# A change to a kernel

A Trainium2 kernel in raw Bass. Each change is traced through the code before it is run; then its result is given, and at the end why.

## The inputs

From the reference program:

~~~python
D_MODEL = 1024
BATCH = 1
SEQ = 512
DEPTH = 2
GRID_W = 64
CTX_LEN = 256
EPS = 1e-6
ROPE_BASE = 10000.0
Q_BLOCK = 128
NEG_INF = -1e30
A_HEADS = 4
A_NOPE = 128
A_ROPE = 64
A_V = 128
A_Q_RANK = 256
A_KV_RANK = 128
B_HEADS = 8
B_KV_HEADS = 2
B_HD = 64
WINDOW = 128
C_HEADS = 4
C_DK = 64
C_DV = 128
C_DECAY_RANK = 16
C_DECAY_TEMP = 16.0
C_CHUNK = 64
D_HEADS = 4
D_KV_HEADS = 2
D_HD = 128
N_BRANCH = 4
BRANCH_W = 512
D_FF = 4 * D_MODEL
A_COLS = A_Q_RANK + A_KV_RANK + A_ROPE
B_COLS = (B_HEADS + 2 * B_KV_HEADS) * B_HD
C_COLS = 2 * C_HEADS * C_DK + 2 * C_HEADS * C_DV + 2 * C_DECAY_RANK
D_COLS = (D_HEADS + 2 * D_KV_HEADS) * D_HD
GATE_COLS = N_BRANCH * D_MODEL
IN_SPLITS = (A_COLS, B_COLS, C_COLS, D_COLS, GATE_COLS)
IN_COLS = A_COLS + B_COLS + C_COLS + D_COLS + GATE_COLS
kernel_name = 'hybrid_parallel_mixer_flow_block'
_drawn_inputs = setup_inputs
def setup_inputs(seed: int = 0) -> dict:
    key = jax.random.key(seed)
    ks = jax.random.split(key, 24)
    f32 = jnp.float32
    L, D = DEPTH, D_MODEL
    def nrm(k, shape, scale):
        return jax.random.normal(k, shape, f32) * scale
    def gain(k, shape):
        return 1.0 + 0.05 * jax.random.normal(k, shape, f32)
    return {
        'x': nrm(ks[0], (BATCH, SEQ, D), 1.0),
        'c': nrm(ks[1], (BATCH, D), 1.0),
        'ctx': nrm(ks[2], (BATCH, CTX_LEN, D), 1.0),
        'c_ctx': nrm(ks[3], (D,), 1.0),
        'ada_w': nrm(ks[4], (L, D, 6 * D), 0.5 * D ** -0.5),
        'ada_b': nrm(ks[5], (L, 6 * D), 0.01),
        'norm1_w': gain(ks[6], (L, D)),
        'norm2_w': gain(ks[7], (L, D)),
        'w_in': nrm(ks[8], (L, D, IN_COLS), D ** -0.5),
        'mla_q_norm_w': gain(ks[9], (L, A_Q_RANK)),
        'mla_w_uq': nrm(ks[10], (L, A_Q_RANK, A_HEADS * (A_NOPE + A_ROPE)), A_Q_RANK ** -0.5),
        'mla_kv_norm_w': gain(ks[11], (L, A_KV_RANK)),
        'mla_w_ukv': nrm(ks[12], (L, A_KV_RANK, A_HEADS * (A_NOPE + A_V)), A_KV_RANK ** -0.5),
        'swa_sink': nrm(ks[13], (L, B_HEADS), 1.0),
        'gla_w_decay': nrm(ks[14], (L, 2, C_DECAY_RANK, C_HEADS * C_DK), C_DECAY_RANK ** -0.5),
        'gla_b_decay': nrm(ks[15], (L, 2, C_HEADS * C_DK), 0.01),
        'gla_norm_w': gain(ks[16], (L, C_DV)),
        'gqa_q_norm_w': gain(ks[17], (L, D_HD)),
        'gqa_k_norm_w': gain(ks[18], (L, D_HD)),
        'w_branch': nrm(ks[19], (L, N_BRANCH, BRANCH_W, D), BRANCH_W ** -0.5),
        'w_o': nrm(ks[20], (L, D, D), D ** -0.5),
        'mlp_w1': nrm(ks[21], (L, D, D_FF), D ** -0.5),
        'mlp_w2': nrm(ks[22], (L, D_FF, D), D_FF ** -0.5),
        'final_norm_w': gain(ks[23], (D,)),
    }
def setup_inputs(seed=0):
    import zlib
    import numpy as np
    out = dict(_drawn_inputs(seed))
    spreads = {}
    factors = {'norm1_w': 3.5,
     'mla_q_norm_w': 8.0,
     'mla_kv_norm_w': 8.0,
     'swa_sink': 64.0,
     'gla_b_decay': 8.0,
     'gla_norm_w': 7.152,
     'gqa_q_norm_w': 8.0,
     'gqa_k_norm_w': 8.0}
    for name, (base, spread) in spreads.items():
        noise = np.random.default_rng([zlib.crc32(name.encode()), seed]).standard_normal(out[name].shape)
        drawn = base * np.exp(spread * noise) if base else spread * noise
        out[name] = __import__('jax').numpy.asarray(drawn.astype(out[name].dtype))
    for name, factor in factors.items():
        out[name] = (out[name] * factor).astype(out[name].dtype)
    return out
~~~

## The kernel

This version passes the check below. Parts that the changes do not touch are left out, as marked.

~~~python
import numpy as np
import concourse.bass as bass
from concourse import mybir
from contextlib import ExitStack, contextmanager
P = 128
D_MODEL, SEQ, CTX, DEPTH, GRID_W = 1024, 512, 256, 2, 64
T = SEQ + CTX
KT = D_MODEL // P
NB, LB = T // P, SEQ // P
EPS, ROPE_BASE, NEG_INF = 1e-6, 10000.0, -1e30
A_HEADS, A_NOPE, A_ROPE, A_V, A_Q_RANK, A_KV_RANK = 4, 128, 64, 128, 256, 128
B_HEADS, B_KV, B_HD, WINDOW = 8, 2, 64, 128
B_GROUP = B_HEADS // B_KV
C_HEADS, C_DK, C_DV, C_RANK, C_TEMP = 4, 64, 128, 16, 16.0
D_HEADS, D_KV, D_HD = 4, 2, 128
N_BRANCH, BRANCH_W, D_FF = 4, 512, 4096
BK = BRANCH_W // P
FF_GROUPS = D_FF // D_MODEL
LEVELS = (64, 32, 16, 8, 4, 2, 1)
# ... lines 20 to 30 left out
ADA_TILES = 6 * D_MODEL // P
ADA_FIRST = 2 * KT
ADA_PER_GROUP = ADA_TILES // (D_FF // D_MODEL)
N_GATE = N_BRANCH * KT
MOD_SHIFT1, MOD_SCALE1, MOD_GATE1, MOD_SHIFT2, MOD_SCALE2, MOD_GATE2 = (KT * n for n in range(6))
PROJ = {
    "C": [("r", h) for h in range(4)] + [("misc", 0), ("q", 0), ("q", 1), ("k", 0), ("k", 1)] + [("v", h) for h in range(4)],
    "A": [("cq", 0), ("cq", 1), ("ckv", 0)],
# ... lines 39 to 44 stand in the diff
COL, N_COLS = {}, 0
for _name, _n in (("ada_b", ADA_TILES), ("norm1", KT), ("norm2", KT), ("final", KT), ("a_q", 2), ("a_kv", 1),
                  ("c_norm", 1), ("d_q", 1), ("d_k", 1), ("c_bias", C_HEADS), ("sink", B_HEADS)):
    COL[_name] = N_COLS
    N_COLS += _n
class Signal:
    def __init__(self, sem, unit=1, half=False, credit=0):
        self.sem, self.unit, self.half, self.credit = sem, unit, half, credit
class Counts:
    def __init__(self, eng):
        self.eng, self.turn, self.jobs, self.rates, self.taken, self.body = eng, None, 0, {}, {}, {}
    def per_turn(self, sig):
        return self.rates.get(sig, self.jobs // 2 if sig.half else self.jobs)
    def next(self, sig, n=1):
        if self.turn is None:
            self.taken[sig] = self.taken.get(sig, 0) + n
            return self.taken[sig] * sig.unit + sig.credit
        self.body[sig] = self.body.get(sig, 0) + n
        first = (self.taken.get(sig, 0) + self.body[sig]) * sig.unit + sig.credit
        return self.turn * (self.per_turn(sig) * sig.unit) + first
    def job_before_last(self, sig):
        done = self.taken.get((sig, "free"), 0)
# ... lines 67 to 73 left out
    def loop(self, turns, jobs, rates={}):
        with self.eng.Fori(0, turns) as turn:
            self.turn, self.jobs, self.rates = turn, jobs, rates
            yield turn
        for key, n in self.body.items():
            sig = key[0] if isinstance(key, tuple) else key
            assert n == self.per_turn(sig), (n, self.per_turn(sig))
            self.taken[key] = self.taken.get(key, 0) + n * turns
        self.turn, self.body = None, {}
# ... lines 83 to 87 left out
    def next(self, slot, sig):
        free = self.last(slot)
        self.declared[sig] = self.declared.get(sig, 0) + 1
        self.held[slot] = (sig.sem, self.declared[sig] + sig.credit)
        return free
    def job_before_last(self, counts, x, sig):
        before = self.declared.get(sig, 0) + sig.credit - 1 + x
# ... lines 95 to 97 left out
        for k, slot in enumerate(last_two):
            self.held[slot] = (sig.sem, self.declared[sig] + sig.credit - 1 + k)
def build(nc, w_ada, w8, w_gate, w_merge, xT, cvec, cols_d, small_d, wdec_d, tabs_d, const_d, glamask_d, winmask_d, out):
# ... lines 101 to 103 left out
    with ctx:
        ROW, N_ROWS = T * 4, 53
# ... lines 106 to 109 left out
        def at(name, shape, dt, offset):
            return nc.alloc_sbuf_tensor_at(name, [P] + shape, dt, offset=arena_at + offset)
        def rows(name, first, n, dt=f32):
            return at(name, [n, T], dt, first * ROW)
        R_X, R_H, R_M, R_Y, R_S = 0, KT, 3 * KT, 4 * KT, 5 * KT
        X = rows("X", R_X, KT)
        Hh, Hl = rows("Hh", R_H, KT, f32r), rows("Hl", R_H + KT, KT, f32r)
# ... lines 117 to 120 left out
        tmp = rows("tmp", R_S, 4)
# ... lines 122 to 124 left out
        qq, kk = rows("qq", R_M, C_HEADS), rows("kk", R_M + C_HEADS, C_HEADS)
        misc = SS[:, 12, :]
        V = rows("V", R_X, 4)
        at_a = (R_S + 4) * ROW
        w_small = at("w_small", [(2 * 6 + 2 * A_HEADS) * P], f32, at_a)
# ... lines 130 to 136 stand in the diff
        for k in range(2):
            raw.append(at(f"raw{k}", [KT, P], f32, offset + k * KT * P * 4))
            wh.append(at(f"wh{k}", [KT, P], f32r, offset + (2 + 2 * k) * KT * P * 4))
            wl.append(at(f"wl{k}", [KT, P], f32r, offset + (3 + 2 * k) * KT * P * 4))
# ... lines 141 to 147 left out
        ada_raw = ada_g_raw
# ... lines 149 to 155 left out
        ident_all, ones = const("ident", [P + 2]), const("ones", [P])
        ident, sel = ident_all[:, 0:P], ident_all[:, P:P + 2]
        cs_wide = const("cs_wide", [KT, 32])
        tab = const("tab", [2 * SEQ + P])
        glamask = const("glamask", [len(LEVELS), P])
        winmask = const("winmask", [2, P])
        mod = const("mod", [ADA_TILES, 2])
        gain1, gain2 = const("gain1", [KT, 2]), const("gain2", [KT, 2])
        cols = const("cols", [2, N_COLS])
        cv, cs = const("cv", [KT * 2]), const("cs", [KT * 2])
# ... lines 166 to 169 left out
        nsink = const("nsink", [B_HEADS])
        cos_t, sin_t, rot_t = tab[:, 0:SEQ], tab[:, SEQ:2 * SEQ], tab[:, 2 * SEQ:2 * SEQ + P]
        slot = [ctx.enter_context(nc.psum_tensor(f"slot{k}", [P, 1024], f32)) for k in range(4)]
# ... lines 173 to 177 left out
        g_kept = nc.dram_tensor("g_kept", [N_GATE, P, T], f32, kind="Internal").ap()
        x_kept = nc.dram_tensor("x_kept", [P, KT, T], f32, kind="Internal").ap()
        def sig(name, **kw):
# ... lines 181 to 187 stand in the diff
        job_done = sig("job_done")
        logits_copied, logits_saved = sig("logits_copied"), sig("logits_saved", unit=16)
        logits_back = [sig(f"logits_back{k}", unit=16) for k in range(2)]
        part_done, ada_g_copied, column_ready, column_read = sig("part_done"), sig("ada_g_copied"), sig("column_ready"), sig("column_read")
        gate_ready, z_read = sig("gate_ready"), sig("z_read")
        ff_read = sig("ff_read", credit=2)
        act_own, dve_own = sig("act_own"), sig("dve_own")
        consts_in, tab_in, small_in = sig("consts_in", unit=16), sig("tab_in", unit=16), sig("small_in", unit=16)
        x_in, x_saved, out_saved = sig("x_in", unit=16), sig("x_saved", unit=16), sig("out_saved", unit=16)
        init_done, cs_ready, silu_e = sig("init_done"), sig("cs_ready"), sig("silu_e")
        nsink_ready = sig("nsink_ready")
        mod_t_ready, mod_done = sig("mod_t_ready"), sig("mod_done")
        mod_read, gain_ready = sig("mod_read"), sig("gain_ready")
        x_squared, part_summed = sig("x_squared"), sig("part_summed")
        squared, sum_done, ln_read, rstd_ready = sig("squared"), sig("sum_done"), sig("ln_read"), sig("rstd_ready")
        scaled, h_high, h_ready, x_updated = sig("scaled"), sig("h_high"), sig("h_ready"), sig("x_updated")
        copied, r_read, tr_done = sig("copied"), sig("r_read"), sig("tr_done")
# ... lines 205 to 220 left out
        def chunks(n):
            return ((0, SEQ), (SEQ, T)) if n == T else ((0, SEQ),)
        def sides(n):
            return ((0, SEQ, 0), (SEQ, T, 1)) if n == T else ((0, SEQ, 0),)
        def col(layer, name, k=0):
# ... lines 226 to 249 left out
            return C_HEADS if branch == "C" else sum(t["last"] for t in attention_tiles(branch, layer))
# ... lines 251 to 259 left out
        def later_steps(branch, layer, hooks):
            n = LATER_GATES[branch]
            steps = [[] for _ in range(hooks)]
            for j in range(n):
                first, end = j * hooks // n, (j + 1) * hooks // n
# ... lines 265 to 286 left out
        VB = at("VB", [NB, P], f32, (R_X + 5) * ROW)
# ... lines 288 to 305 left out
        def output_parts(branch, tile, dst):
            if branch == "B":
                g, n = tile["g"], tile["n"]
                src = values_at[0:B_HD, 0:tile["width"]].rearrange("p (a o s) -> p o a s", o=2, s=P)
                return [(dst[odd * B_HD:(odd + 1) * B_HD, 2 * g:2 * g + 2, n * P:(n + 1) * P], src[:, odd, :, :]) for odd in range(2)]
            return [(dst[:, tile["h"], tile["q0"]:tile["q0"] + tile["width"]], values_at[:, 0:tile["width"]])]
        SIZES = []
        for b in BRANCHES:
            SIZES += [KT] * (N_PROJ[b] + LATER_GATES[b]) + [BK] * KT
        SIZES += [KT] * (KT + 2 * FF_GROUPS * KT)
        N_JOBS = len(SIZES)
        ADA_STEPS = [x for x in range(2 * KT) if x % 4 < 3]
        @block.sync
# ... lines 319 to 329 stand in the diff
                if jobs >= 2:
                    sp.wait_ge(low_done.sem, jobs - 1)
                tile(src, raw, raw_full, jobs % 2, size)
                jobs += 1
# ... lines 334 to 386 left out
        def _(pool):
# ... lines 388 to 397 left out
                    pool.dma_start(tab[:, :], tabs_d[1 if b == "D" else 0]).then_inc(tab_in.sem, 16)
                if b == "A":
                    pool.dma_start(w_small[:, :], small_d[layer]).then_inc(small_in.sem, 16)
# ... lines 401 to 407 stand in the diff
                    pool.wait_ge(x_saved.sem, w.next(x_saved))
                tables("C", layer)
                for b, after in zip(BRANCHES, BRANCHES[1:] + "M"):
                    if b == "C":
                        pool.wait_ge(copied.sem, w.next(copied, COPIES["C"] + (OTHER_COPIES if layer else 0)))
# ... lines 413 to 432 left out
        def _(pe):
            w, slots = Counts(pe), Slots(init_done)
            jobs = [0]
            parts_done = [0]
            def mm(dst, lhsT, rhs, start=True, stop=True):
                return pe.matmul(dst, lhsT, rhs, start=start, stop=stop)
# ... lines 439 to 447 left out
            def job(x_high, x_low, n, release, per_k=None, x=None, modulate=None):
                p = jobs[0] % 2
                pe.wait_ge(low_done.sem, w.next(low_done))
                if x is None:
                    pe.wait_ge(*slots.next(2 * p, release))
                else:
                    pe.wait_ge(release.sem, slots.job_before_last(w, x, release))
                if modulate is not None:
# ... lines 456 to 474 stand in the diff
                    strip = slice(32 * (k % 4), 32 * (k % 4 + 1))
                    last = mm(dst[strip, :], cs_wide[:, k, :], tile[:, k, :], start=k < 4, stop=k >= 4)
                last.then_inc(ada_read.sem, 1)
            def modulation_columns(src, n):
                pe.wait_ge(*slots.next(3, mod_read))
                for t in range(n):
                    last = mm(slot[3][:, 2 * t:2 * t + 2], src[:, t * P:(t + 1) * P], sel)
                last.then_inc(mod_done.sem, 1)
# ... lines 483 to 494 left out
            def later_gate(layer, g, part, first_k, end_k):
# ... lines 496 to 509 left out
                dst, lo, hi = (later[:, 0:SEQ], 0, SEQ) if part == 0 else (later[:, 0:CTX], SEQ, T)
# ... lines 511 to 543 left out
            def decay_logits(h):
                pe.wait_ge(*slots.next("c0" if h else 1, la_read))
                for lo, hi in chunks(T):
                    last = mm(decay_slot(h)[:, lo:hi], tab[64:64 + 2 * C_RANK, h * P:(h + 1) * P], misc[64:64 + 2 * C_RANK, lo:hi])
                last.then_inc(z_done.sem, 1)
            def project(branch, nq):
                plan = PROJ[branch]
                for n in range(len(plan) + 1):
# ... lines 552 to 558 stand in the diff
                        pe.wait_ge(copied.sem, w.next(copied, EARLY_COPIES))
                        pe.wait_ge(tab_in.sem, w.next(tab_in))
                        decay_logits(0)
                    kind, j = plan[n - 1]
                    beside = 1 + 2 * ((n - 1) % 2)
                    if kind == "v":
                        pe.wait_ge(copied.sem, slots.declared[copied] - (n < len(plan)))
# ... lines 566 to 583 left out
                pe.wait_ge(copied.sem, w.next(copied, COPIES["C"] - EARLY_COPIES))
                chain_begins()
                steps = later_steps("C", layer, C_HEADS * (len(LEVELS) + 1))
# ... lines 587 to 715 left out
                    if i > LAG and tiles[i - LAG - 1]["last"]:
# ... lines 717 to 744 left out
            def merge(branch, layer, nq, groups):
# ... lines 746 to 749 left out
                for x in range(KT):
                    p = jobs[0] % 2
                    pe.wait_ge(low_done.sem, w.next(low_done))
                    pe.wait_ge(*slots.next(2 * p, z_read))
                    split_product(slot[2 * p], wh[p], wl[p], Yh, Yl, nq, BK).then_inc(job_done.sem, 1)
                    jobs[0] += 1
# ... lines 756 to 762 stand in the diff
                def group(loop):
                    for x in range(KT):
                        hidden(x, loop)
                    for x in range(KT):
                        back(x, loop)
# ... lines 768 to 771 left out
                slots.after_loop(ff_read, (FF_GROUPS - 2) * 2 * KT, (2 * p, 2 * (1 - p)))
                group("last")
                norm_sum(nq)
                if ada:
# ... lines 776 to 791 stand in the diff
                    project(b, nq)
                    if b == "C":
# ... lines 794 to 799 stand in the diff
                    if b != "C":
                        attention(b, layer)
                    merge(b, layer, nq, outputs(b, layer))
# ... lines 803 to 807 left out
        def _(act):
            w = Counts(act)
            jobs = [0]
            kept = [0]
            def done(ins):
                ins.then_inc(act_own.sem, 1)
                act.wait_ge(act_own.sem, w.next(act_own))
            def high(n, p):
                act.wait_ge(raw_full[p].sem, w.next(raw_full[p]))
                act.activation(wh[p][:, 0:SIZES[n], :], raw[p][:, 0:SIZES[n], :], ACT.Copy).then_inc(high_done.sem, 1)
            def square(k, n):
                if k == 2 or k >= 4:
                    act.wait_ge(part_summed.sem, w.next(part_summed))
# ... lines 821 to 827 stand in the diff
                    square(*square_before)
                act.wait_ge(job_done.sem, w.next(job_done))
                jobs[0] += 1
                return n % 2
            def rsqrt(src, n, dim, rstd, sums_to_take=1):
                act.wait_ge(sum_done.sem, w.next(sum_done, sums_to_take))
                act.activation(rstd[:, 0:n], src[:, 0:n], ACT.Ln, scale=1.0 / dim, bias=epsc[:, 0:1]).then_inc(ln_read.sem, 1)
# ... lines 835 to 839 left out
            def later_out(layer, part):
# ... lines 841 to 847 left out
                dst, src = (logits_out[:, 0:SEQ], later[:, 0:SEQ]) if part == 0 else (logits_out[:, SEQ:T], later[:, 0:CTX])
                act.activation(dst, src, ACT.Copy).then_inc(logits_copied.sem, 1)
                if part == last_part(layer):
                    if layer == 0:
                        g = kept[0]
                        act.activation(mod_g_t[g % 2][:, :], later_ada, ACT.Copy).then_inc(ada_g_copied.sem, 1)
                        if g > 0:
                            act.activation(mod[:, ADA_FIRST + g - 1, :], later_cols, ACT.Copy).then_inc(column_read.sem, 1)
                    kept[0] += 1
            def later_high(more):
# ... lines 858 to 870 stand in the diff
                                            scale=gain[:, k, side:side + 1], bias=mod[:, shift_at + k, side:side + 1]))
                    act.activation(Hh[:, k, 0:n], tmp[:, k % 2, 0:n], ACT.Copy).then_inc(h_high.sem, 1)
            def decays(layer, h):
# ... lines 874 to 876 left out
                act.activation(diff[0][:, 0:T], diff[0][:, 0:T], ACT.Ln, bias=1.0).then_inc(abs_ready.sem, 1)
            def project(branch, layer, nq):
                plan = PROJ[branch]
                def copy_out(n, kind, j, s):
# ... lines 881 to 885 left out
                    elif branch == "C" and kind in "qk":
                        dst, scale = (qq, C_DK ** -0.5) if kind == "q" else (kk, 1.0)
# ... lines 888 to 906 left out
                for n in range(len(plan) + 1):
# ... lines 908 to 918 left out
                    if kind == "v":
                        act.wait_ge(tr_done.sem, w.next(tr_done))
                        dst = VB[:, :, :].rearrange("p a t -> p (a t)") if branch == "B" else V[:, j, :]
# ... lines 922 to 1011 left out
                    if i - 1 > LAG and tiles[i - LAG - 2]["last"]:
# ... lines 1013 to 1038 left out
            def merge(branch, nq):
                act.preload_act_table(ACT.Sigmoid)
                for x in range(KT):
# ... lines 1042 to 1047 left out
                    act.activation(tmp[:, p, 0:nq], logits_in[x % 2][:, 0:nq], ACT.Sigmoid).then_inc(gate_ready.sem, 1)
                    act.wait_ge(job_done.sem, w.next(job_done))
                    jobs[0] += 1
                act.preload_act_table_set(EXP_AND_LN)
                act.wait_ge(z_read.sem, w.next(z_read, 2))
# ... lines 1053 to 1065 stand in the diff
                        if final and x > KT:
                            act.wait_ge(ff_read.sem, w.next(ff_read))
                            square(x - KT - 1, nq)
                        act.wait_ge(job_done.sem, w.next(job_done))
                        if x < KT:
                            act.activation(tmp[:, p, 0:nq], slot[2 * p][:, 0:nq], ACT.Relu).then_inc(relu_ready.sem, 1)
                    if final:
                        act.wait_ge(ff_read.sem, w.next(ff_read))
                        square(KT - 1, nq)
                    else:
                        act.wait_ge(ff_read.sem, w.next(ff_read, KT))
                def high_at(m):
# ... lines 1078 to 1099 stand in the diff
                    project(b, layer, nq)
                    if b == "C":
                        branch_c(layer, nq)
# ... lines 1103 to 1117 left out
        def _(dve):
            w = Counts(dve)
            jobs = [0]
            def done(ins):
                ins.then_inc(dve_own.sem, 1)
                dve.wait_ge(dve_own.sem, w.next(dve_own))
            def low(n, p=None):
                p = n % 2
                dve.wait_ge(high_done.sem, w.next(high_done))
                dve.tensor_tensor(wl[p][:, 0:SIZES[n], :], raw[p][:, 0:SIZES[n], :], wh[p][:, 0:SIZES[n], :].bitcast(f32),
                                  ALU.subtract).then_inc(low_done.sem, 1)
# ... lines 1129 to 1143 left out
            def add_squares(k, n):
                dve.wait_ge(x_squared.sem, w.next(x_squared))
                if 0 < k < KT - 1:
                    before = tmp[:, 0, 0:n] if k == 1 else tmp[:, 3, 0:n]
                    dve.tensor_tensor(tmp[:, 3, 0:n], before, tmp[:, k % 2, 0:n], ALU.add).then_inc(part_summed.sem, 1)
# ... lines 1149 to 1161 stand in the diff
                if gain is None:
                    for k in range(KT):
# ... lines 1164 to 1179 stand in the diff
                r = slice(0, parts)
                dve.tensor_tensor(t[r, 0:SEQ], rotated_at[r, 0:SEQ], sin_t[r, :], ALU.mult).then_inc(rot_read.sem, 1)
                done(dve.tensor_tensor(row[r, 0:SEQ], src[r, 0:SEQ], cos_t[r, :], ALU.mult))
                dve.wait_ge(rot_read.sem, w.next(rot_read))
                dve.tensor_tensor(row[r, 0:SEQ], row[r, 0:SEQ], t[r, 0:SEQ], ALU.add).then_inc(roped.sem, 1)
# ... lines 1185 to 1224 left out
            def branch_c(layer, nq):
                f, b = slice(0, C_DK), slice(C_DK, P)
                dve.wait_ge(copied.sem, w.next(copied, COPIES["C"] + (OTHER_COPIES if layer else 0)))
# ... lines 1228 to 1251 left out
                for h in range(C_HEADS):
# ... lines 1253 to 1285 left out
                    def state_step(step):
                        for part, order in orders:
# ... lines 1288 to 1290 left out
                            else:
                                ins = dve.scalar_tensor_tensor(out=state[part, dst, :], in0=state[part, src, :], scalar=dec[part, src:src + 1],
# ... lines 1293 to 1349 left out
            def attention(branch, layer):
# ... lines 1351 to 1353 left out
                for i in range(len(tiles) + LAG + 2):
# ... lines 1355 to 1381 left out
                    if i - 1 > LAG and tiles[i - LAG - 2]["last"]:
                        dve.wait_ge(y_high.sem, w.next(y_high))
                        for (lo_, ps), (hi_, _) in zip(output_parts(branch, tiles[i - LAG - 2], Yl), output_parts(branch, tiles[i - LAG - 2], Yh)):
                            ins = dve.tensor_tensor(lo_, ps, hi_.bitcast(f32), ALU.subtract)
                        ins.then_inc(y_low.sem, 1)
            def modulation_columns(first, n):
                dve.wait_ge(mod_done.sem, w.next(mod_done))
                dve.tensor_copy(mod[:, first:first + n, :], slot[3][:, 0:2 * n].rearrange("p (a s) -> p a s", s=2)).then_inc(mod_read.sem, 1)
                dve.wait_ge(mod_read.sem, w.next(mod_read))
            def modulation_ready(layer, first, end, gain, name, scale_at):
                bias = cols[:, layer, COL["ada_b"] + first:COL["ada_b"] + end].unsqueeze(2).to_broadcast([P, end - first, 2])
                done(dve.tensor_tensor(mod[:, first:end, :], mod[:, first:end, :], bias, ALU.add))
                done(dve.tensor_scalar_add(gain[:, :, :], mod[:, scale_at:scale_at + KT, :], 1.0))
                nw = cols[:, layer, COL[name]:COL[name] + KT].unsqueeze(2).to_broadcast([P, KT, 2])
                dve.tensor_tensor(gain[:, :, :], gain[:, :, :], nw, ALU.mult).then_inc(gain_ready.sem, 1)
            def merge(branch, layer, nq):
                for x in range(KT):
# ... lines 1399 to 1408 left out
                    else:
# ... lines 1410 to 1412 left out
                        dve.tensor_tensor(m, m, t, ALU.add).then_inc(merged.sem, 1)
                        dve.wait_ge(merged.sem, w.next(merged))
                    jobs[0] += 1
                if branch == BRANCHES[0]:
                    dve.wait_ge(z_read.sem, w.next(z_read, KT))
            def mlp(nq, ada):
# ... lines 1419 to 1432 stand in the diff
                        if 0 < x <= KT:
                            hidden_low(1 - p, x - 1)
                        if final and x > KT:
                            add_squares(x - KT - 1, nq)
                        dve.wait_ge(job_done.sem, w.next(job_done))
                        if x < KT:
                            dve.wait_ge(relu_ready.sem, w.next(relu_ready))
                            if ada and x in ADA_STEPS:
                                modulation_out(first_tile + ADA_STEPS.index(x), p)
                            dve.tensor_tensor(tmp[:, 2 + p, 0:nq], slot[2 * p][:, 0:nq], tmp[:, p, 0:nq], ALU.mult).then_inc(ff_read.sem, 1)
                        if x >= KT:
                            if ada and x in ADA_STEPS:
                                modulation_out(first_tile + ADA_STEPS.index(x), p)
                            add_to_x(x - KT, 2 * p, MOD_GATE2, nq).then_inc(ff_read.sem, 1)
# ... lines 1447 to 1454 stand in the diff
                for lo, hi, side in sides(n):
                    ins = dve.scalar_tensor_tensor(out=X[:, k, lo:hi], in0=slot[where][:, lo:hi], scalar=mod[:, gate_at + k, side:side + 1],
                                                   in1=X[:, k, lo:hi], op0=ALU.mult, op1=ALU.add)
                return ins
# ... lines 1459 to 1465 stand in the diff
            done(dve.reciprocal(cs[:, :], cs[:, :]))
            done(dve.memset(cs_wide[:, :, :], 0.0))
            dve.tensor_tensor(cs_wide[:, :, 0:2], cs[:, :].rearrange("p (k s) -> p k s", s=2), cv[:, :].rearrange("p (k s) -> p k s", s=2),
# ... lines 1469 to 1489 stand in the diff
                    project(b, layer, nq)
                    if b == "C":
                        branch_c(layer, nq)
# ... lines 1493 to 1516 left out
def rope_table(dim):
    half, quarter = dim // 2, dim // 4
# ... lines 1519 to 1531 left out
def kernel(x, c, ctx, c_ctx, ada_w, ada_b, norm1_w, norm2_w, w_in, mla_q_norm_w, mla_w_uq, mla_kv_norm_w, mla_w_ukv,
# ... lines 1533 to 1543 left out
    ada, w8, w_gate, w_merge, cols, small, wdec = [], [], [], [], [], [], []
# ... lines 1545 to 1597 left out
~~~

## The check

Each version is built for the chip and then run in the instruction-level simulator with its race detector on. The run must end, and the outputs must be finite and agree with the reference within bounds. A version can fail by a data race, a semaphore race, a deadlock, NaN or inf, wrong values, a read of memory that it has not written, or a refusal by the build. The simulator fills memory that was never written with NaN and refuses most reads of bytes that still belong to an earlier tile. The race detector takes semaphore waits and drains, with what follows from them, as order. Queue order serves between TensorE's matmuls and transposes, except in the row-tile case below; on another engine it does not order a compute instruction's write after an earlier compute instruction's read, whatever the distance. It also counts as data races, when nothing orders them, two engines on one PSUM bank and 32-partition quadrant, reads included; two matmuls from different row tiles of one tiling mode into one bank and quadrant; and two Pool instructions in which different Q7 cores both read or both write the same 16 partitions, the cores being counted from each operand's start partition. A wait on an engine's compute instruction covers its earlier compute instructions. Most reads of SBUF or PSUM bytes last written under another tensor's name are refused, padding included.

## Change 1, to the kernel above

~~~diff
--- before.py
+++ after.py
@@ -39,6 +39,7 @@
     "B": [("q", j) for j in range(4)] + [("k", 0), ("v", 0)],
     "D": [("q", j) for j in range(4)] + [("k", 0), ("k", 1), ("v", 0), ("v", 1)],
 }
+FIRST_PIECES = KT // 2
 N_PROJ = {b: len(PROJ[b]) for b in BRANCHES}
 LATER_GATES = {"C": 12, "A": 8, "B": 8, "D": 4}
 FIRST_GATE = {b: sum(LATER_GATES[a] for a in BRANCHES[:n]) for n, b in enumerate(BRANCHES)}
@@ -130,7 +131,8 @@
         w_uq = w_small[:, 0:2 * 6 * P].rearrange("p (k n) -> p k n", k=2)
         w_ukv = w_small[:, 2 * 6 * P:].rearrange("p (h n) -> p h n", n=P)
         VA = rows("VA", R_S, 4)
-        ada_first = [at(f"ada_first{k}", [ADA_FIRST // 2, KT, P], f32, R_H * ROW + k * (ADA_FIRST // 2) * D_MODEL * 4) for k in range(2)]
+        ada_first_at = [R_M * ROW + c * 4 * D_MODEL * 4 for c in range(3)] + [(R_S + 7) * ROW]
+        ada_first = [at(f"ada_first{c}", [4, KT, P], f32, ada_first_at[c]) for c in range(FIRST_PIECES)]
         mod_t = at("mod_t", [ADA_TILES * P], f32, (R_S + 4) * ROW)
         offset = N_ROWS * ROW
         raw, wh, wl = [], [], []
@@ -181,7 +183,9 @@
             return Signal(ctx.enter_context(nc.semaphore(name)), **kw)
         raw_full = [sig(f"raw_full{k}", unit=16, half=True) for k in range(2)]
         ada_full = [sig(f"ada_full{k}", unit=16, half=True) for k in range(2)]
-        ada_first_full = [sig(f"ada_first_full{k}", unit=16) for k in range(2)]
+        ada_first_full = [sig(f"ada_first_full{c}", unit=16) for c in range(FIRST_PIECES)]
+        x_first = [sig(f"x_first{k}", unit=16) for k in range(2)]
+        masks_in = sig("masks_in", unit=16)
         ada_g_full = [sig(f"ada_g_full{k}", unit=16) for k in range(2)]
         ada_read = sig("ada_read")
         high_done, low_done = sig("high_done"), sig("low_done")
@@ -319,11 +323,15 @@
         def _(sp):
             def tile(src, dst, full, p, size):
                 sp.dma_start(dst[p][:, 0:size, :], src).then_inc(full[p].sem, 16)
-            for dst, src in ((cv[:, :], cvec), (cols[:, :, :], cols_d), (ident_all[:, :], const_d),
-                             (glamask[:, :, :], glamask_d), (winmask[:, :, :], winmask_d)):
+            for dst, src in ((cv[:, :], cvec), (cols[:, :, :], cols_d), (ident_all[:, :], const_d)):
                 sp.dma_start(dst, src).then_inc(consts_in.sem, 16)
             for k in range(2):
-                sp.dma_start(ada_first[k][:, :, :, :], w_ada[k * (ADA_FIRST // 2):(k + 1) * (ADA_FIRST // 2)].rearrange("t p k n -> p t k n")).then_inc(ada_first_full[k].sem, 16)
+                half = slice(k * KT // 2, (k + 1) * KT // 2)
+                sp.dma_start(X[:, half, :], xT[:, half, :]).then_inc(x_first[k].sem, 16)
+            for c in range(FIRST_PIECES):
+                for a in range(2):
+                    src = w_ada[a * KT + 2 * c:a * KT + 2 * c + 2].rearrange("t p k n -> p t k n")
+                    sp.dma_start(ada_first[c][:, 2 * a:2 * a + 2, :, :], src).then_inc(ada_first_full[c].sem, 16)
             jobs = at8 = gates = merges = kept = outs = 0
             def weights(src, size):
                 nonlocal jobs
@@ -401,7 +409,8 @@
             for layer in range(DEPTH):
                 nq = queries(layer)
                 if layer == 0:
-                    pool.dma_start(X[:, :, :], xT).then_inc(x_in.sem, 16)
+                    for dst, src in ((glamask[:, :, :], glamask_d), (winmask[:, :, :], winmask_d)):
+                        pool.dma_start(dst, src).then_inc(masks_in.sem, 16)
                 else:
                     pool.wait_ge(ff_read.sem, w.next(ff_read, 2 * FF_GROUPS * KT))
                     pool.dma_start(x_kept, X[:, :, :]).then_inc(x_saved.sem, 16)
@@ -456,19 +465,40 @@
                     modulation_in(slot[2 * p][:, T:T + P], ada_full[modulate], ada_raw[modulate])
                 split_product(slot[2 * p], wh[p], wl[p], x_high, x_low, n, KT, per_k).then_inc(job_done.sem, 1)
                 jobs[0] += 1
-            def first_modulation():
-                pe.wait_ge(*slots.next(2, mod_t_ready))
-                pe.wait_ge(*slots.next(3, mod_t_ready))
-                per_bank = SEQ // P
-                for n in range(ADA_FIRST // per_bank):
-                    half, t = divmod(n * per_bank, ADA_FIRST // 2)
-                    if t == 0:
-                        pe.wait_ge(ada_first_full[half].sem, w.next(ada_first_full[half]))
-                    dst = slot[2 + n // 2][:, (n % 2) * SEQ:(n % 2 + 1) * SEQ].rearrange("p (a s) -> p a s", s=P)
-                    for k in range(KT):
-                        strip = slice(32 * (k % 4), 32 * (k % 4 + 1))
-                        last = mm(dst[strip], cs_wide[:, k, :], ada_first[half][:, t:t + per_bank, k, :], start=k < 4, stop=k >= 4)
-                    last.then_inc(ada_read.sem, per_bank)
+            def first_modulation(c):
+                pe.wait_ge(*slots.next(2 + c // 2, mod_t_ready))
+                pe.wait_ge(ada_first_full[c].sem, w.next(ada_first_full[c], 2))
+                dst = slot[2 + c // 2][:, (c % 2) * SEQ:(c % 2 + 1) * SEQ].rearrange("p (a s) -> p a s", s=P)
+                for k in range(KT):
+                    strip = slice(32 * (k % 4), 32 * (k % 4 + 1))
+                    last = mm(dst[strip], cs_wide[:, k, :], ada_first[c][:, :, k, :], start=k < 4, stop=k >= 4)
+                last.then_inc(ada_read.sem, 4)
+            def first_columns(c):
+                pe.wait_ge(*slots.next(c // 2, mod_read))
+                pe.wait_ge(mod_t_ready.sem, w.next(mod_t_ready))
+                for t in range(4):
+                    at = (c % 2) * SEQ + 2 * t
+                    last = mm(slot[c // 2][:, at:at + 2], mod_t[:, (4 * c + t) * P:(4 * c + t + 1) * P], sel)
+                last.then_inc(mod_done.sem, 1)
+            def two_jobs(x_high, x_low, n, release, per_k, modulate=None):
+                pair = []
+                for j in range(2):
+                    p = jobs[0] % 2
+                    pe.wait_ge(low_done.sem, w.next(low_done))
+                    pe.wait_ge(*slots.next(2 * p, release))
+                    if j == 0 and modulate is not None:
+                        modulation_in(slot[2 * p][:, T:T + P], ada_full[modulate], ada_raw[modulate])
+                    pair.append(p)
+                    jobs[0] += 1
+                for k in range(KT):
+                    pe.wait_ge(per_k.sem, w.next(per_k))
+                    for p in pair:
+                        for a, (wp, xp) in enumerate(((wh[p], x_high), (wh[p], x_low), (wl[p], x_high))):
+                            for lo, hi in chunks(n):
+                                last = mm(slot[2 * p][:, lo:hi], wp[:, k, :], xp[:, k, lo:hi],
+                                          start=k == 0 and a == 0, stop=k == KT - 1 and a == 2)
+                        if k == KT - 1:
+                            last.then_inc(job_done.sem, 1)
             def modulation_in(dst, full, tile):
                 pe.wait_ge(full.sem, w.next(full))
                 for k in range(KT):
@@ -552,7 +582,11 @@
                     if n < len(plan):
                         kind = plan[n][0]
                         narrow = kind in ("r", "q", "cq")
-                        job(Hh, Hl, nq if narrow else T, r_read if kind == "r" else copied, per_k=h_ready if branch == "C" and n == 0 else None)
+                        if branch == "C" and n == 0 and jobs[0] > 0:
+                            two_jobs(Hh, Hl, nq, r_read, h_ready)
+                        elif branch != "C" or n != 1 or jobs[0] == 1:
+                            job(Hh, Hl, nq if narrow else T, r_read if kind == "r" else copied,
+                                per_k=h_ready if branch == "C" and n == 0 else None)
                     if n == 0:
                         continue
                     if branch == "C" and n == EARLY:
@@ -756,7 +790,10 @@
             def mlp(nq, ada):
                 def hidden(x, loop):
                     n = ADA_STEPS.index(x) % 2 if ada and x in ADA_STEPS else None
-                    job(Hh, Hl, nq, ff_read, per_k=h_ready if loop == "first" and x == 0 else None, x=x if loop == "loop" else None, modulate=n)
+                    if loop == "first" and x == 0:
+                        two_jobs(Hh, Hl, nq, ff_read, h_ready, n)
+                    elif loop != "first" or x > 1:
+                        job(Hh, Hl, nq, ff_read, x=x if loop == "loop" else None, modulate=n)
                 def back(x, loop):
                     n = ADA_STEPS.index(KT + x) % 2 if ada and KT + x in ADA_STEPS else None
                     job(Uh, Ul, nq, ff_read, per_k=u_low if x == 0 else None, x=KT + x if loop == "loop" else None, modulate=n)
@@ -776,16 +813,16 @@
                     pe.wait_ge(*slots.last(0))
                     pe.wait_ge(*slots.last(2))
                     modulation_columns(mod_t, ADA_TILES)
-            pe.wait_ge(consts_in.sem, w.next(consts_in, 5))
+            pe.wait_ge(consts_in.sem, w.next(consts_in, 3))
             pe.wait_ge(init_done.sem, w.next(init_done))
             pe.wait_ge(cs_ready.sem, w.next(cs_ready))
             for layer in range(DEPTH):
                 nq = queries(layer)
                 if layer == 0:
-                    first_modulation()
-                    pe.wait_ge(mod_t_ready.sem, w.next(mod_t_ready, 2))
-                    modulation_columns(mod_t, ADA_FIRST)
                     norm_sum(T)
+                    for c in range(FIRST_PIECES):
+                        first_modulation(c)
+                        first_columns(c)
                 for b in BRANCHES:
                     if b in "BD":
                         pe.wait_ge(tab_in.sem, w.next(tab_in))
@@ -794,6 +831,8 @@
                         branch_c(layer, nq)
                     if b == "A":
                         branch_a(nq)
+                    if b == "B" and layer == 0:
+                        pe.wait_ge(masks_in.sem, w.next(masks_in, 2))
                     if b in "BD":
                         pe.wait_ge(copied.sem, w.next(copied, COPIES[b]))
                         pe.wait_ge(roped.sem, w.next(roped, sum(kind != "v" for kind, _ in PROJ[b])))
@@ -821,7 +860,7 @@
                 act.activation(tmp[:, k % 2, 0:n], X[:, k, 0:n], ACT.Square).then_inc(x_squared.sem, 1)
             def begin_job(square_before=None):
                 n = jobs[0] % N_JOBS
-                if n + 1 < N_JOBS:
+                if (n > 0 or jobs[0] == 0) and n + 1 < N_JOBS:
                     high(n + 1, (n + 1) % 2)
                 if square_before is not None:
                     act.wait_ge(x_updated.sem, w.next(x_updated))
@@ -858,13 +897,19 @@
                 if more:
                     n = (jobs[0] + 1) % N_JOBS
                     high(n, n % 2)
-            def norm(n, gain, shift_at):
+            def norm(n, gain, shift_at, first=False):
                 act.wait_ge(part_summed.sem, w.next(part_summed))
                 rsqrt(slot[1], n, D_MODEL, tmp[:, 2, :])
                 if gain is None:
                     return
-                act.wait_ge(gain_ready.sem, w.next(gain_ready))
+                n_job = jobs[0] % N_JOBS
+                if not first:
+                    high(n_job + 1, (n_job + 1) % 2)
                 for k in range(KT):
+                    if first and k == KT - 2:
+                        high(0, 0)
+                    if k == 0 or first and k % 2 == 0:
+                        act.wait_ge(gain_ready.sem, w.next(gain_ready))
                     act.wait_ge(scaled.sem, w.next(scaled))
                     for lo, hi, side in sides(n):
                         done(act.activation(tmp[:, k % 2, lo:hi], tmp[:, k % 2, lo:hi], ACT.Identity,
@@ -1053,13 +1098,13 @@
                 if branch != BRANCHES[0]:
                     act.wait_ge(merged.sem, w.next(merged, KT))
             def mlp(nq):
-                def group(n, final):
+                def group(n, final, first=False):
                     def hidden_high(p, j):
                         act.wait_ge(ff_read.sem, w.next(ff_read))
                         act.activation(Uh[:, j, 0:nq], tmp[:, 2 + p, 0:nq], ACT.Copy).then_inc(u_high.sem, 1)
                     for x in range(2 * KT):
                         p = (n + x) % 2
-                        if not (final and x == 2 * KT - 1):
+                        if not (first and x == 0) and not (final and x == 2 * KT - 1):
                             high_at(n + x + 1)
                         if 0 < x <= KT:
                             hidden_high(1 - p, x - 1)
@@ -1078,22 +1123,26 @@
                     act.wait_ge(raw_full[m % 2].sem, w.next(raw_full[m % 2]))
                     act.activation(wh[m % 2][:, 0:KT, :], raw[m % 2][:, 0:KT, :], ACT.Copy).then_inc(high_done.sem, 1)
                 n = jobs[0] % N_JOBS
-                with w.loop(FF_GROUPS - 1, 2 * KT):
+                group(n, False, first=True)
+                with w.loop(FF_GROUPS - 2, 2 * KT):
                     group(n, False)
                 group(n, True)
                 jobs[0] += 2 * KT * FF_GROUPS
             act.preload_act_table_set(EXP_AND_LN)
-            act.wait_ge(consts_in.sem, w.next(consts_in, 5))
+            act.wait_ge(consts_in.sem, w.next(consts_in, 3))
             act.wait_ge(init_done.sem, w.next(init_done))
             act.activation(cs[:, :], cv[:, :], ACT.Exp, scale=-1.0).then_inc(silu_e.sem, 1)
             for layer in range(DEPTH):
                 nq = queries(layer)
                 if layer == 0:
-                    act.wait_ge(x_in.sem, w.next(x_in))
                     for k in range(KT):
+                        if k % (KT // 2) == 0:
+                            half = x_first[k // (KT // 2)]
+                            act.wait_ge(half.sem, w.next(half))
                         square(k, T)
-                high(0, 0)
-                norm(T, gain1, MOD_SHIFT1)
+                else:
+                    high(0, 0)
+                norm(T, gain1, MOD_SHIFT1, layer == 0)
                 if layer:
                     act.wait_ge(x_saved.sem, w.next(x_saved))
                 for b in BRANCHES:
@@ -1149,13 +1198,17 @@
                     dve.wait_ge(part_summed.sem, w.next(part_summed))
             def begin_job(squares_before=None):
                 n = jobs[0] % N_JOBS
-                if n + 1 < N_JOBS:
+                if (n > 0 or jobs[0] == 0) and n + 1 < N_JOBS:
                     low(n + 1)
                 if squares_before is not None:
                     add_squares(*squares_before)
                 dve.wait_ge(job_done.sem, w.next(job_done))
                 jobs[0] += 1
                 return n % 2
+            def low_part(k, n):
+                dve.wait_ge(h_high.sem, w.next(h_high))
+                dve.tensor_tensor(Hl[:, k, 0:n], tmp[:, k % 2, 0:n], Hh[:, k, 0:n].bitcast(f32), ALU.subtract).then_inc(h_ready.sem, 1)
+                dve.wait_ge(h_ready.sem, w.next(h_ready))
             def norm(n, gain, layer):
                 dve.wait_ge(rstd_ready.sem, w.next(rstd_ready))
                 rstd = tmp[:, 2, 0:n]
@@ -1164,16 +1217,41 @@
                         dve.scalar_tensor_tensor(out=M[:, k, 0:n], in0=X[:, k, 0:n], scalar=col(layer, "final", k), in1=rstd,
                                                  op0=ALU.mult, op1=ALU.mult).then_inc(out_ready.sem, 1)
                     return
-                def low_part(k):
-                    dve.wait_ge(h_high.sem, w.next(h_high))
-                    dve.tensor_tensor(Hl[:, k, 0:n], tmp[:, k % 2, 0:n], Hh[:, k, 0:n].bitcast(f32), ALU.subtract).then_inc(h_ready.sem, 1)
-                    dve.wait_ge(h_ready.sem, w.next(h_ready))
                 for k in range(KT):
                     if k >= 2:
-                        low_part(k - 2)
+                        low_part(k - 2, n)
                     dve.tensor_tensor(tmp[:, k % 2, 0:n], X[:, k, 0:n], rstd, ALU.mult).then_inc(scaled.sem, 1)
-                low_part(KT - 2)
-                low_part(KT - 1)
+                    if k == 1:
+                        low(jobs[0] % N_JOBS + 1)
+                low_part(KT - 2, n)
+                low_part(KT - 1, n)
+            def first_norm(layer):
+                for half in x_first:
+                    dve.wait_ge(half.sem, w.next(half))
+                dve.wait_ge(rstd_ready.sem, w.next(rstd_ready))
+                for c in range(FIRST_PIECES):
+                    dve.wait_ge(ada_read.sem, w.next(ada_read, 4))
+                    src = slot[2 + c // 2][:, (c % 2) * SEQ:(c % 2 + 1) * SEQ]
+                    dve.tensor_copy(mod_t[:, c * SEQ:(c + 1) * SEQ], src).then_inc(mod_t_ready.sem, 1)
+                    for k in (2 * c, 2 * c + 1):
+                        if c > 0:
+                            low_part(k - 2, T)
+                        dve.tensor_tensor(tmp[:, k % 2, 0:T], X[:, k, 0:T], tmp[:, 2, 0:T], ALU.mult).then_inc(scaled.sem, 1)
+                    if c == FIRST_PIECES - 1:
+                        low(0)
+                    two = slice(2 * c, 2 * c + 2)
+                    shift_scale = mod[:, 0:ADA_FIRST, :].rearrange("p (a k) s -> p a k s", a=2)[:, :, two, :]
+                    dve.wait_ge(mod_done.sem, w.next(mod_done))
+                    columns = slot[c // 2][:, (c % 2) * SEQ:(c % 2) * SEQ + 8].rearrange("p (a k s) -> p a k s", a=2, k=2)
+                    dve.tensor_copy(shift_scale, columns).then_inc(mod_read.sem, 1)
+                    dve.wait_ge(mod_read.sem, w.next(mod_read))
+                    bias = cols[:, layer, COL["ada_b"]:COL["ada_b"] + ADA_FIRST].rearrange("p (a k) -> p a k", a=2)[:, :, two]
+                    done(dve.tensor_tensor(shift_scale, shift_scale, bias.unsqueeze(3).to_broadcast([P, 2, 2, 2]), ALU.add))
+                    done(dve.tensor_scalar_add(gain1[:, two, :], mod[:, MOD_SCALE1 + 2 * c:MOD_SCALE1 + 2 * c + 2, :], 1.0))
+                    nw = cols[:, layer, COL["norm1"] + 2 * c:COL["norm1"] + 2 * c + 2].unsqueeze(2).to_broadcast([P, 2, 2])
+                    dve.tensor_tensor(gain1[:, two, :], gain1[:, two, :], nw, ALU.mult).then_inc(gain_ready.sem, 1)
+                low_part(KT - 2, T)
+                low_part(KT - 1, T)
             def rope(row, rotated_at, t, parts=P, src=None):
                 src = row if src is None else src
                 dve.wait_ge(rot_done.sem, w.next(rot_done))
@@ -1419,14 +1497,14 @@
                 n = jobs[0] % N_JOBS
                 def modulation_out(tile, p):
                     dve.tensor_copy(mod_t[:, bass.ds(tile * P, P)], slot[2 * p][:, T:T + P])
-                def group(first_tile, final):
+                def group(first_tile, final, first=False):
                     def hidden_low(p, j):
                         dve.wait_ge(u_high.sem, w.next(u_high))
                         dve.tensor_tensor(Ul[:, j, 0:nq], tmp[:, 2 + p, 0:nq], Uh[:, j, 0:nq].bitcast(f32), ALU.subtract).then_inc(u_low.sem, 1)
                         dve.wait_ge(u_low.sem, w.next(u_low))
                     for x in range(2 * KT):
                         p = (n + x) % 2
-                        if not (final and x == 2 * KT - 1):
+                        if not (first and x == 0) and not (final and x == 2 * KT - 1):
                             dve.wait_ge(high_done.sem, w.next(high_done))
                             q = 1 - p
                             dve.tensor_tensor(wl[q][:, 0:KT, :], raw[q][:, 0:KT, :], wh[q][:, 0:KT, :].bitcast(f32), ALU.subtract).then_inc(low_done.sem, 1)
@@ -1447,8 +1525,9 @@
                     dve.wait_ge(ff_read.sem, w.next(ff_read, 2 * KT))
                     if final:
                         add_squares(KT - 1, nq)
-                with w.loop(FF_GROUPS - 1, 2 * KT) as turn:
-                    group(turn * ADA_PER_GROUP, False)
+                group(0, False, first=True)
+                with w.loop(FF_GROUPS - 2, 2 * KT) as turn:
+                    group(turn * ADA_PER_GROUP + ADA_PER_GROUP, False)
                 group(ADA_PER_GROUP * (FF_GROUPS - 1), True)
                 jobs[0] += 2 * KT * FF_GROUPS
             def add_to_x(k, where, gate_at, n):
@@ -1459,7 +1538,7 @@
             dve.memset(rowmax[:, 0:1], 0.0).then_inc(ff_read.sem, ff_read.credit)
             dve.memset(epsc[:, :], EPS)
             dve.memset(ones[:, :], 1.0).then_inc(init_done.sem, 1)
-            dve.wait_ge(consts_in.sem, w.next(consts_in, 5))
+            dve.wait_ge(consts_in.sem, w.next(consts_in, 3))
             dve.wait_ge(init_done.sem, w.next(init_done))
             dve.wait_ge(silu_e.sem, w.next(silu_e))
             done(dve.tensor_scalar_add(cs[:, :], cs[:, :], 1.0))
@@ -1469,21 +1548,20 @@
                               ALU.mult).then_inc(cs_ready.sem, 1)
             for layer in range(DEPTH):
                 nq = queries(layer)
+                sinks = cols[:, layer, COL["sink"]:COL["sink"] + B_HEADS]
+                dve.tensor_scalar(nsink[:, :], sinks, -1.0, None, ALU.mult).then_inc(nsink_ready.sem, 1)
                 if layer == 0:
                     for k in range(KT):
                         add_squares(k, T)
-                    for k in range(2):
-                        dve.wait_ge(ada_read.sem, w.next(ada_read, ADA_FIRST // 2))
-                        half = ADA_FIRST // 2 * P
-                        dve.tensor_copy(mod_t[:, k * half:(k + 1) * half], slot[2 + k][:, 0:half]).then_inc(mod_t_ready.sem, 1)
-                modulation_columns(0, ADA_TILES if layer else ADA_FIRST)
-                modulation_ready(layer, 0, ADA_FIRST, gain1, "norm1", MOD_SCALE1)
-                dve.tensor_scalar(nsink[:, :], cols[:, layer, COL["sink"]:COL["sink"] + B_HEADS], -1.0, None, ALU.mult).then_inc(nsink_ready.sem, 1)
+                    first_norm(layer)
+                else:
+                    modulation_columns(0, ADA_TILES)
+                    modulation_ready(layer, 0, ADA_FIRST, gain1, "norm1", MOD_SCALE1)
+                    low(0)
+                    norm(T, gain1, layer)
+                dve.wait_ge(nsink_ready.sem, w.next(nsink_ready))
                 if layer == 0:
-                    dve.wait_ge(x_in.sem, w.next(x_in))
-                low(0)
-                norm(T, gain1, layer)
-                dve.wait_ge(nsink_ready.sem, w.next(nsink_ready))
+                    dve.wait_ge(masks_in.sem, w.next(masks_in, 2))
                 for b in BRANCHES:
                     if b in "BD":
                         dve.wait_ge(tab_in.sem, w.next(tab_in))
~~~

### Trace

1. Diff in order.
   - `FIRST_PIECES = 4`.
   - `ada_first` becomes four 16 KiB pieces, at rows 24 to 39 and from row 47.
   - Semaphores `ada_first_full` x4, `x_first` x2, `masks_in`.
   - SP loads X in halves, then two DMAs per piece. Pool loads the masks instead of X.
   - PE: `first_modulation(c)` (slots 2, 3), `first_columns(c)` (slots 0, 1), `two_jobs`. `project` and `hidden` use `two_jobs`. `consts_in` count is 3, plus a PE mask wait.
   - ACT and DVE: `begin_job` skips, `norm` takes the next job's high/low, the MLP first group is peeled, `first_norm` is added, and `nsink` moves.

2. Space. ROW is 3072 bytes and a piece is 4*8*128*4 = 16384. Three pieces are 49152 bytes, which is 16 rows: 24 to 39, ending at R_S = 40. The fourth starts at row 47 and ends at 52.33, below 53. `mod_t` starts at row 44, and the first phase writes 16*128*4 = 8192 bytes, to row 46.67. `tmp` holds rows 40 to 43. `Hh`/`Hl` (rows 8 to 23) are now free for the norm. `qq`, `kk` and `misc` (row 52) are written by ACT after a `job_done`, which PE issues after its reads of the pieces. No overlap is live.

3. Tile order. Piece c holds w_ada tiles 2c, 2c+1, 8+2c, 9+2c. `first_columns` writes column 2t+s with t = 2a+k, and DVE reads it as `(a k s)`. These match, and the bias and gain slices use the same `two`. All operands have at most three free dims. Both DMAs of a piece are awaited at 32.

4. Do the slots order PE against DVE? Piece 0 takes slot 2 (init). Piece 1 waits `mod_t_ready` >= 1. Piece 2 takes slot 3 (init). Piece 3 waits >= 3. Columns 0 use slot 0 (init), columns 1 wait `mod_read` >= 1, columns 2 wait on slot 1's holder from `norm_sum`, and columns 3 wait `mod_read` >= 3. Column reads of `mod_t` wait for 1, 2, 3, 4. The banks alternate, and each reuse follows the increment of the engine that read the slot (ACT's for columns 2, DVE's otherwise). `ada_read` still totals 16.

5. Can `first_norm` and ACT block each other? At c=0 DVE gives scaled 1 and 2, then gain 1. ACT does k=0 and k=1. At c=1 DVE takes `h_high` 1, overwrites tmp 0, and so on. At c=3 DVE gives scaled 7 and 8, then `low(0)` waits `high_done`. ACT issues `high(0, 0)` at k=6 before its fourth gain wait. No cycle.

6. `project` in C. In layer 0 with jobs=0, `job` runs at n=0 and n=1 because jobs[0] == 1. In layer 1 `two_jobs` runs at n=0 and n=1 is skipped. ACT and DVE prepare job 1 of layer 1 in `norm` and skip it in `begin_job`. The counts agree. Two accumulation groups are open, but they lie in slots 0 and 2, different banks.

7. MLP preparation. `norm` converts job n+1, and the first group skips `high_at` at x=0. One conversion is moved, none is lost. The earlier user of those buffers was job n-1, whose `job_done` both engines took.

8. Modulation inside the MLP pair. `ADA_STEPS = [x for x in range(2 * KT) if x % 4 < 3]` is 0, 1, 2, 4, 5, ... Both x=0 and x=1 carry an ada tile when `ada` holds. In `hidden(0, "first")`, n = 0, and `two_jobs(Hh, Hl, nq, ff_read, h_ready, n)` does `if j == 0 and modulate is not None`. Only tile 0 is multiplied. `hidden(1, "first")` computes n = 1 but `elif loop != "first" or x > 1` is false, so nothing is issued. Is tile 1 taken anywhere else? `back` starts at x = 8, so no. PE never waits `ada_full[1]` for tile 1 and never gives its `ada_read`.

9. Consumer side. DVE in the first group at x=1 still runs `modulation_out(first_tile + 1, p)`. Jobs before the MLP number 33+19+22+20+8 = 102, which is even, so p=1 and DVE copies slot[2][:, 768:896]. Those columns hold old data (written at least by `first_modulation(1)`), so `mod_t` tile 1 would be a wrong shift tile for layer 1. That is certain wrong data.

10. Buffer side. The next odd tile is tile 3 at x=4, using `ada_full[1]` and `ada_raw[1]`. PE's count there is one load behind: it waits 16, the value that tile 1's load gives, while tile 3's load would bring 32. The SP waits are in left-out lines. With two buffers, a reload of `ada_raw[1]` needs two more `ada_read`s beyond the earlier total. Tile 0 and tile 2 supply them, although tile 1 was never read. Tile 3's DMA then starts after x=2, and PE at x=4 reads `ada_raw[1]` with nothing that orders it behind that DMA. Tile 1's own DMA was never awaited either, so the two writes to the buffer may also be unordered. The Trainium skill on DMA says only the full completion count orders a DMA's data, and that DMAs on one queue are not ordered.

11. Does it hang instead? On a two-back rule, tile 4 needs three reads: tiles 0, 2, 3. These exist after x=4, and PE's even-buffer waits are exact. The printed lines show no cycle. A deeper prefetch in the hidden SP lines could make one. The lag on `ada_full[1]` persists for every later odd tile, loop turns included, so the race repeats. It could also be reported as a semaphore race, if the increments of tiles 1 and 3 can both meet the wait at 16.

12. Masks. DVE waits for both before the branches and PE before B. Any reads of `glamask` or `winmask` by ACT would be in left-out lines.

13. Weighing. The lost modulation of tile 1 is certain. It leaves one wrong tile in the layer-1 modulation and moves PE's waits on `ada_full[1]` one load early. With the race detector on, the unordered access to `ada_raw[1]` in layer 0's first MLP group is met before any output is compared. A data race is forecast, with wrong values, a semaphore race or a hang as the less likely labels.

Verdict before the run: it fails with a data race (chance of passing: 4 in 100).

### Result

The version failed with a data race.

~~~text
RaceCondition: Single-core race (core 0)
READ(ada_g_raw1_80) without proper synchronization with prior op WRITE(ada_g_raw1_80) that updates ada_full1 to 32, but this READ only waited on ada_full1 >= 16. The prior op is SDMA packets on SWDGE queue 0 (qPoolDynamic) engines 0,1,2,3,4,5,6,7,8,9,10,11,12,13,14,15 (#11 on engine 0).
Prior Instruction I-1273 :  PL DMACopy out=[dt.float32@ada_g_raw1_80_set:[[1024, 128], [1, 1024]], R64[Pool_bcreg0_lo:Pool_bcreg0_hi]] in=[dt.float32@ada_dram_set:R[Pool_tmp_1271][[1024, 128], [1, 1024]], R64[Pool_bcreg0_lo:Pool_bcreg0_hi]] queue=qPoolDynamic mode=Copy oob_is_err=True cce_op=AluOpType.bypass single_packet=False ant_dge_precooked=False  update:S[ada_full1]+=16
Current Instruction I-8401 :  PE Matmult wait:S[ada_full1]>=16 out=[dt.float32@slot0_set+768:[[1024, 32], [1, 128]]] in=[dt.float32@ada_g_raw1_80_set:[[1024, 128], [1, 128]], dt.float32@cs_wide_86_set:[[256, 128], [1, 32]]] start_tensor_calc=True stop_tensor_calc=False tile_size=(128, 32) tile_position=(0, 0) 
~~~

## Trying a fix

Steps 8 and 10 found this fault. `two_jobs` drops tile 1, so PE's wait for `ada_full1` >= 16 at `slot0_set+768` guards a read of `ada_g_raw1_80` after the load that brings 32. The second job has to take its own tile, buffer and signal.

~~~diff
--- before.py
+++ after.py
@@ -487,6 +487,6 @@
                     pe.wait_ge(low_done.sem, w.next(low_done))
                     pe.wait_ge(*slots.next(2 * p, release))
-                    if j == 0 and modulate is not None:
-                        modulation_in(slot[2 * p][:, T:T + P], ada_full[modulate], ada_raw[modulate])
+                    if modulate is not None:
+                        modulation_in(slot[2 * p][:, T:T + P], ada_full[modulate + j], ada_raw[modulate + j])
                     pair.append(p)
                     jobs[0] += 1
~~~

The pair starts at x=0, where `modulate` is 0, so job j takes buffer j: tile 0 into slot 0, tile 1 into slot 2. The first group again has 12 reads, six waits per buffer, and DVE copies real data at x=1. Both modulation groups end before the paired products start, so clearing bank bits loses no partial sum. Without `ada` nothing changes. The remaining risk is a second fault in the new norm or mask ordering, likely in left-out lines. Chance of passing: 77 in 100.

The patched version passed the check.

The run confirms that the race is gone and that no second fault shows in the simulator; the patched version was not run on a chip. The patch cures the fault: tile 1 is multiplied again, with its own wait and its own `ada_read`. The pair, the per-k products and the moved conversions all stay. Job 0's products now also stand behind the wait for tile 1's load.

## Why change 1 failed

The rule comes from the message and the Trainium skill's page on DMA: only the full completion count shows that a load has landed. Before the change each `hidden(x, loop)` issued its own `job` with its own `n`, so every load of an odd tile met one wait and one set of products.

A chip would be harmed too. PE could read a half-written tile, and DVE copies an uncomputed slot 2 region into tile 1 of `mod_t` in any case.

The trace in hindsight. The forecast was right. Steps 8 and 10 decided it. False are step 10's "The SP waits" and step 11's "hidden SP lines": the message puts this DMA on `queue=qPoolDynamic`, issued by Pool. Step 10's "never awaited" is false as well: the wait for 16 that PE reaches at x=4 is the one that tile 1's load should meet, only it comes too late. Step 10's reload timing, its doubt about the two writes and step 11's two-back rule rested on left-out lines; the message confirms only the unordered read. Step 9's second fault, stale data in tile 1, is absent from the patched version. That pass also closes, for the simulator, the mask reads left open in step 12.

To carry over. When two loop trips are fused into one helper, list every side task each trip carried, with its buffer index and its wait, and check that the helper does each of them. Where the waiting engine computes each value from its own earlier waits, as `w.next` does, a skipped wait on a cumulative semaphore leaves the later waits on it one load short.
